# A change to a kernel

A Trainium2 kernel in Tile for eight cores. Each change is traced through the code before it is run; then its result is given, and at the end why.

## The inputs

From the reference program:

~~~python
D_MODEL = 1024
BATCH = 1
SEQ = 256
DEPTH = 2
GRID_W = 64
N_META = 16
HEAD_DIM = 64
N_Q_HEADS = D_MODEL // HEAD_DIM
N_KV_HEADS = 4
GROUP = N_Q_HEADS // N_KV_HEADS
QKV_WIDTH = (N_Q_HEADS + 2 * N_KV_HEADS) * HEAD_DIM
Q_BLOCK = 128
ROPE_AXIS = HEAD_DIM // 2
ROPE_THETA = 10000.0
D_RNN = D_MODEL
N_RG_BLOCKS = 4
RG_BW = D_RNN // N_RG_BLOCKS
CONV_W = 4
CONV_LEFT = 2
RG_C = 8.0
D_FF = 2816
N_ATTN = (DEPTH + 1) // 2
N_REC = DEPTH // 2
NORM_EPS = 1e-6
kernel_name = "hybrid_gqa_rglru_macaron_encoder"
_drawn_inputs = setup_float32
def setup_float32(seed: int = 0) -> dict:
    key = jax.random.key(0)
    ks = jax.random.split(key, 20)
    nrm = lambda k, shape, fan_in: jax.random.normal(k, shape, jnp.float32) * (fan_in ** -0.5)
    a0 = jax.random.uniform(ks[14], (N_REC, 2, D_RNN), jnp.float32, 0.9, 0.999)
    return {
        "x": jax.random.normal(ks[0], (BATCH, SEQ, D_MODEL), jnp.float32),
        "meta_tokens": jax.random.normal(ks[1], (N_META, D_MODEL), jnp.float32),
        "norm_gains": 1.0 + 0.05 * jax.random.normal(ks[2], (DEPTH, 6, D_MODEL), jnp.float32),
        "ffn_w_in": nrm(ks[3], (DEPTH, 2, D_MODEL, 2 * D_FF), D_MODEL),
        "ffn_w_out": nrm(ks[4], (DEPTH, 2, D_FF, D_MODEL), D_FF),
        "attn_w_qkv": nrm(ks[5], (N_ATTN, D_MODEL, QKV_WIDTH), D_MODEL),
        "attn_q_gain": 1.0 + 0.05 * jax.random.normal(ks[6], (N_ATTN, HEAD_DIM), jnp.float32),
        "attn_k_gain": 1.0 + 0.05 * jax.random.normal(ks[7], (N_ATTN, HEAD_DIM), jnp.float32),
        "attn_w_o": nrm(ks[8], (N_ATTN, N_Q_HEADS * HEAD_DIM, D_MODEL), N_Q_HEADS * HEAD_DIM),
        "rec_w_in": nrm(ks[9], (N_REC, D_MODEL, 2 * D_RNN), D_MODEL),
        "rec_conv_w": nrm(ks[10], (N_REC, CONV_W, D_RNN), CONV_W),
        "rec_conv_b": 0.01 * jax.random.normal(ks[11], (N_REC, D_RNN), jnp.float32),
        "rec_gate_w": nrm(ks[12], (N_REC, 2, 2, N_RG_BLOCKS, RG_BW, RG_BW), RG_BW),
        "rec_gate_b": 0.01 * jax.random.normal(ks[13], (N_REC, 2, 2, D_RNN), jnp.float32),
        "rec_lambda": jnp.log(a0) - jnp.log1p(-a0),
        "rec_w_out": nrm(ks[15], (N_REC, D_RNN, D_MODEL), D_RNN),
    }
def setup_float32(seed=0):
    import zlib
    import numpy as np
    out = dict(_drawn_inputs(seed))
    spreads = {}
    factors = {'rec_conv_b': 4.296, 'rec_gate_b': 34.252}
    for name, (base, spread) in spreads.items():
        noise = np.random.default_rng([zlib.crc32(name.encode()), seed]).standard_normal(out[name].shape)
        drawn = base * np.exp(spread * noise) if base else spread * noise
        out[name] = __import__('jax').numpy.asarray(drawn.astype(out[name].dtype))
    for name, factor in factors.items():
        out[name] = (out[name] * factor).astype(out[name].dtype)
    return out
def setup_inputs():
    return {k: jnp.asarray(v).astype(jnp.bfloat16) for k, v in setup_float32(0).items()}
~~~

## The kernel

This version passes the check below.

~~~python
import ml_dtypes
import numpy as np
import concourse.bass as bass
from concourse import mybir
AF = mybir.ActivationFunctionType
ALU = mybir.AluOpType
BF = mybir.dt.bfloat16
F32 = mybir.dt.float32
W = [12, 11, 11]
NC = len(W)
T = [8 * w for w in W]
OFF = [sum(T[:i]) for i in range(NC)]
L = 272
EPS = 1e-6
MT = [0, 128, 224]
def input_shard_spec():
    every = ("core_a", "core_b", "hbm")
    return {
        "ffn_w_out": (None, None, every, None),
        "attn_w_o": (None, every, None),
        "rec_w_out": (None, every, None),
        "rec_gate_w": (None, None, None, ("core_a", "core_b"), None, "hbm"),
    }
def _tables():
    inv = 1.0 / (10000.0 ** (np.arange(0, 32, 2, dtype=np.float32) / 32.0))
    n = np.arange(256)
    row = np.concatenate([np.zeros(16), n // 64]).astype(np.float32)
    col = np.concatenate([np.zeros(16), n % 64]).astype(np.float32)
    theta = np.concatenate([row[:, None] * inv, col[:, None] * inv], axis=-1).astype(np.float32)
    cos = np.tile(np.cos(theta).T, (4, 1)).astype(np.float32)
    sin = np.tile(np.sin(theta).T, (4, 1)).astype(np.float32)
    mats = np.zeros((128, 9, 128), np.float32)
    mats[:, 0] = np.eye(128)
    mats[:, 1] = 1.0 / 1024
    mats[:, 2] = 1.0
    rot = np.zeros((64, 64), np.float32)
    for i in range(32):
        rot[i + 32, i] = -1.0
        rot[i, i + 32] = 1.0
    blk = np.full((64, 64), 1.0 / 64)
    for h in range(2):
        s = slice(64 * h, 64 * h + 64)
        mats[s, 3, s] = blk
        mats[s, 4, s] = rot
        mats[0:64, 5, s] = blk
        mats[0:64, 6, s] = np.eye(64)
        mats[0:64, 7, s] = rot
    return np.stack([cos, sin], 1), mats.reshape(128, -1).astype(ml_dtypes.bfloat16)
def kernel(tc, ins, outs):
    nc = tc.nc
    out = outs[0]
    cs_np, mats_np = _tables()
    cs_dr = nc.inline_tensor(np.ascontiguousarray(cs_np.reshape(128, -1)), name="rope_tab")
    mats_dr = nc.inline_tensor(mats_np, name="mats_tab")
    pid = nc.sync.partition_id()
    with (
        tc.sbuf_pool(name="per", bufs=1) as per,
        tc.sbuf_pool(name="wk", bufs=1) as wk,
        tc.psum_pool(name="ps", bufs=2) as pp,
        tc.tile_pool(name="dr", bufs=1, space=bass.MemoryType.DRAM) as drp,
    ):
        def psum(tag, dt=F32):
            return pp.tile([128, 512 if dt == F32 else 1024], dt, tag=tag, name=tag, bufs=2 if tag in ("o", "s", "ga") else 1)
        dma = nc.sync.dma_start
        mats = per.tile([128, 9, 128], BF, name="mats")
        rows = per.tile([96, 128], BF, name="rows")
        rows2 = per.tile([18, 128], BF, name="rows2")
        XT = [per.tile([T[c], 1024], BF, name=f"xt{c}") for c in range(NC)]
        x, meta = ins["x"], ins["meta_tokens"]
        mats3 = mats_dr[:, :].rearrange("p (a b) -> p a b", a=9)
        adma = nc.scalar.dma_start
        adma(out=XT[0][16:T[0], :], in_=x[0, 0:T[0] - 16, :])
        adma(out=XT[0][0:16, :], in_=meta[:, :])
        adma(out=mats[:, 0:2, :], in_=mats3[:, 0:2, :])
        dma(out=rows[:], in_=ins["norm_gains"][:, :, :].rearrange("l i (f d) -> (l i f) d", d=128))
        WI, WO = {}, {}
        feed = []
        DEP = mybir.DependencyInfo(mybir.DependencyClass.Sync, mybir.DependencyReason.DATA)
        def tick(ins, n=1):
            for _ in range(n):
                if feed:
                    ds = feed.pop(0)()
                    for d in ds if isinstance(ds, list) else [ds]:
                        tc.add_manual_dep(d.ins, ins.ins.name, DEP)
        def add_wi(l, f, n=2, first=False):
            t = per.tile([128, 8, 2, 352], BF, name=f"wi{l}{f}")
            src = ins["ffn_w_in"][l, f].rearrange("(k p) n -> p k n", p=128)
            for gu in range(2):
                for k in range(0, 8, n):
                    feed.append(lambda k=k, gu=gu: dma(out=t[:, k:k + n, gu, :], in_=src[:, k:k + n, bass.ds(pid * 352 + gu * 2816, 352)]))
            WI[l, f] = t
        def add_wo(l, f):
            t = per.tile([128, 3, 1024], BF, name=f"wo{l}{f}")
            src = ins["ffn_w_out"][l, f]
            for k in range(2):
                feed.append(lambda k=k: dma(out=t[:, k, :], in_=src[128 * k:128 * k + 128, :]))
            nc.gpsimd.memset(t[0:32, 2, :], 0.0)
            feed.append(lambda: dma(out=t[32:128, 2, :], in_=src[256:352, :]))
            WO[l, f] = t
        nc.scalar.preload_act_table_set("natural_log_exp_and_others")
        def load_x(c):
            feed.append(lambda: dma(out=XT[c][:], in_=x[0, OFF[c] - 16:OFF[c] - 16 + T[c], :]))
        add_wi(0, 0)
        load_x(1)
        feed.insert(4, feed.pop())
        add_wo(0, 0)
        load_x(2)
        feed.insert(11, feed.pop())
        for d in feed:
            d()
        feed.clear()
        sel = [per.tile([128, w], BF, name=f"sel{w}") for w in (12, 11)]
        for t in sel:
            w = t.shape[1]
            dma(out=t[:], in_=mats_dr[:, bass.ds(pid * w, w)])
        SEL = [sel[0], sel[1], sel[1]]
        own = pid * 128
        half = pid % 2
        oth = ((pid // 2) * 2 + (1 - half)) * 128
        kvh = (pid // 2) * 64
        cw, cb = ins["rec_conv_w"], ins["rec_conv_b"]
        dma(out=rows2[16:17, :].rearrange("a (b c) -> a b c", b=2), in_=ins["attn_q_gain"][:, :].unsqueeze(1).to_broadcast([1, 2, 64]))
        dma(out=rows2[17:18, :].rearrange("a (b c) -> a b c", b=2), in_=ins["attn_k_gain"][:, :].unsqueeze(1).to_broadcast([1, 2, 64]))
        dma(out=rows2[0:4, :], in_=cw[0, :, bass.ds(own, 128)])
        dma(out=rows2[4:5, :], in_=cb[:, bass.ds(own, 128)])
        dma(out=rows2[5:7, :], in_=ins["rec_lambda"][0, :, bass.ds(own, 128)])
        dma(out=rows2[7:11, :], in_=ins["rec_gate_b"][0, :, :, bass.ds(own, 128)].rearrange("a b c -> (a b) c"))
        dma(out=rows2[11:15, :], in_=cw[0, :, bass.ds(oth, 128)])
        dma(out=rows2[15:16, :], in_=cb[:, bass.ds(oth, 128)])
        def F(out, in_):
            feed.append(lambda: dma(out=out, in_=in_))
        F(mats[:, 2:9, :], mats3[:, 2:9, :])
        wqkv = per.tile([128, 8, 256], BF, name="wqkv")
        qsrc = ins["attn_w_qkv"][0].rearrange("(k p) n -> p k n", p=128)
        for k in range(0, 8, 4):
            F(wqkv[:, k:k + 4, 0:128], qsrc[:, k:k + 4, bass.ds(own, 128)])
        F(wqkv[:, :, 128:192], qsrc[:, :, bass.ds(kvh + 1024, 64)])
        F(wqkv[:, :, 192:256], qsrc[:, :, bass.ds(kvh + 1280, 64)])
        cs = per.tile([128, 2, L], F32, name="cs")
        F(cs[:], cs_dr[:, :].rearrange("p (a b) -> p a b", a=2))
        w_o = per.tile([128, 1024], BF, name="w_o")
        F(w_o[:], ins["attn_w_o"][0])
        add_wi(0, 1)
        add_wo(0, 1)
        add_wi(1, 0)
        add_wo(1, 0)
        wr = per.tile([128, 8, 384], BF, name="wr")
        rsrc = ins["rec_w_in"][0].rearrange("(k p) n -> p k n", p=128)
        for i, o in enumerate((own, own + 1024, oth + 1024)):
            for k in range(0, 8, 4):
                F(wr[:, k:k + 4, 128 * i:128 * i + 128], rsrc[:, k:k + 4, bass.ds(o, 128)])
        wg = per.tile([128, 2, 4, 128], BF, name="wg")
        gsrc = ins["rec_gate_w"][0, :, :, 0].rearrange("a b i j -> i (a b) j")
        F(wg[:, 0], gsrc[bass.ds(half * 128, 128)])
        F(wg[:, 1], gsrc[bass.ds((1 - half) * 128, 128)])
        wro = per.tile([128, 1024], BF, name="wro")
        F(wro[:], ins["rec_w_out"][0])
        add_wi(1, 1)
        add_wo(1, 1)
        ident = mats[:, 0, :]
        mean1 = mats[:, 1, :]
        ones = mats[:, 2, :]
        eps = per.tile([128, 1], F32, name="eps")
        nc.vector.memset(eps[:], EPS)
        one = per.tile([128, 1], F32, name="one")
        nc.vector.memset(one[:], 1.0)
        tiny = per.tile([128, 1], F32, name="tiny")
        nc.vector.memset(tiny[:], 1e-18)
        G = per.tile([128, 96], F32, name="G")
        G2 = per.tile([128, 18], F32, name="G2")
        GP = per.tile([128, 96], F32, name="GP")
        QZ = per.tile([128, 2, L], BF, name="QZ")
        KD = per.tile([128, L], BF, name="KD")
        nc.gpsimd.memset(QZ[:], 0.0)
        V = per.tile([128, NC, 2, 128], BF, name="V")
        nc.gpsimd.memset(V[:], 1.0)
        WT = per.tile([128, 512], BF, name="WT")
        nc.vector.memset(WT[:], 0.0)
        def warm(n, tag="o"):
            p = psum(tag)
            for _ in range(n):
                nc.tensor.matmul(p[:], WT[:, 0:128], WT[:], start=True, stop=True)
        def gain(i, c, n=None):
            return G[:, 8 * i:8 * i + 8].unsqueeze(2).to_broadcast([128, 8, W[c]])
        def gpost(i, c):
            return GP[:, 8 * i:8 * i + 8].unsqueeze(2).to_broadcast([128, 8, W[c]])
        XN = [per.tile([128, 8, 8, W[c]], BF, name=f"xn{c}") for c in range(NC)]
        SEND = [per.tile([128, 8, 8, W[c]], BF, name=f"send{c}") for c in range(NC)]
        RECV = [per.tile([128, 8, 8, W[c]], BF, name=f"recv{c}") for c in range(NC)]
        FIN = [drp.tile([8, W[c], 1024], BF, name=f"fin{c}") for c in range(NC)]
        HR = [per.tile([128, 8, W[c]], F32, name=f"hr{c}") for c in range(NC)]
        def rsqrt(o, i, scale=1.0, n=128):
            ln = wk.tile(list(o.shape), F32, tag=f"ln{o.shape[-1]}_{len(o.shape)}", name="ln")
            nc.scalar.activation(ln[:], i, AF.Ln, bias=eps[:n], scale=scale)
            return nc.scalar.activation(o, ln[:], AF.Exp, scale=-0.5)
        X0 = [per.tile([128, 8, T[c]], BF, name=f"x0{c}") for c in range(NC)]
        def gains():
            pt = psum("o", BF)
            nc.tensor.transpose(pt[:, 0:96], rows[:], ident[0:96, 0:96])
            nc.vector.tensor_copy(G[:], pt[:, 0:96])
        def half_gains():
            nc.vector.tensor_copy(GP[:], G[:, 0:96])
            for l in range(2):
                for i in (1, 5):
                    s = slice(8 * (6 * l + i), 8 * (6 * l + i) + 8)
                    nc.vector.tensor_scalar_mul(GP[:, s], GP[:, s], 0.5)
        DGX = [per.tile([128, 128], BF, name=f"dgx{c}") for c in range(NC)]
        SS, PN = {}, {}
        def first_stats(c):
            n = T[c]
            junk = wk.tile([128, 1024], BF, tag="junk", name="junk")
            ss = wk.tile([128, 2], F32, tag=f"ss{c}", name="ss")
            rr = wk.tile([128, 1], F32, tag=f"rr{c}", name="rr")
            nc.scalar.activation(junk[:n, 0:512], XT[c][:, 0:512], AF.Square, accum_out=ss[:n, 0:1])
            nc.vector.tensor_tensor_reduce(junk[:n, 512:1024], XT[c][:, 512:1024], XT[c][:, 512:1024], 1.0 / 1024, EPS,
                                           ALU.mult, ALU.add, accum_out=ss[:n, 1:2])
            if c == 0:
                gains()
            SS[c] = ss, rr
        def first_rstd(c):
            n = T[c]
            ss, rr = SS[c]
            nc.scalar.activation(rr[:n], ss[:n, 0:1], AF.Ln, bias=ss[:n, 1:2], scale=1.0 / 1024)
            nc.scalar.activation(rr[:n], rr[:n], AF.Exp, scale=-0.5)
            nc.vector.tensor_scalar_mul(DGX[c][:n, :n], ident[0:n, 0:n], rr[:n])
        def first_norm(c):
            n = T[c]
            PN[c] = []
            for h in range(2):
                pt = psum("s")
                for f in range(4):
                    g = 4 * h + f
                    nc.tensor.matmul(pt[:, f * n:(f + 1) * n], XT[c][:, 128 * g:128 * g + 128], DGX[c][:n, :n], start=True, stop=True)
                PN[c].append(pt)
        def first_gain(c):
            n = T[c]
            for h, pt in enumerate(PN.pop(c)):
                nc.vector.tensor_tensor(X0[c][:, 4 * h:4 * h + 4, :], pt[:, 0:4 * n].rearrange("p (f t) -> p f t", f=4),
                                        G[:, 4 * h:4 * h + 4].unsqueeze(2).to_broadcast([128, 4, n]), ALU.mult)
        def residual(c):
            pt = psum("s")
            pw = 16
            for f in range(8):
                nc.tensor.matmul(pt[:, pw * f:pw * f + W[c]], XT[c][:, 128 * f:128 * f + 128], SEL[c][0:T[c], :], start=True, stop=True)
            nc.vector.tensor_copy(HR[c][:], pt[:, 0:8 * pw].rearrange("p (f w) -> p f w", f=8)[:, :, 0:W[c]])
        nsem = NC * 13
        with tc.collective(
            replica_groups=[list(range(8))],
            shared_outs=[t[:] for t in XN + RECV + FIN],
            sems=nsem,
        ) as cc:
            sems = list(cc.sems)
            def send_out(c):
                s = sems.pop()
                inc = cc.remote_dma_broadcast_einops(
                    RECV[c][:].rearrange("p r f w -> p r (f w)"),
                    SEND[c][:].rearrange("p r f w -> p r (f w)"),
                    remote_sem=s, rearrange="R p S f -> S p R f")
                cc.wait_inc(s, inc, acquire=[RECV[c][:]])
            def gather(c, src):
                s = sems.pop()
                inc = cc.remote_dma_broadcast_einops(
                    XN[c][:].rearrange("p r f w -> p r (f w)"),
                    src[:].rearrange("p f w -> p (f w)"),
                    remote_sem=s, repeat="R p f -> S p R f")
                cc.wait_inc(s, inc, acquire=[XN[c][:]])
            def evict(c, po, f0, nf, eng):
                dst = SEND[c][:, :, f0:f0 + nf, :].rearrange("p r f w -> p f r w")
                src = po[:, 0:nf * T[c]].rearrange("p (f r w) -> p f r w", f=nf, r=8)
                if eng == 0:
                    nc.scalar.copy(dst, src)
                else:
                    nc.vector.tensor_copy(dst, src)
            def params():
                pt = psum("o", BF)
                nc.tensor.transpose(pt[:, 0:18], rows2[:], ident[0:18, 0:18])
                nc.vector.tensor_copy(G2[:], pt[:, 0:18])
                nc.vector.memset(G2[64:128, 17:18], 1.0)
            class Item:
                pass
            def out_piece(it, g):
                c = it.c
                n = T[c]
                po = psum("o")
                for f, k in [(f, k) for ks in ((0, 1), (2,)) for f in range(4) for k in ks if k < len(it.rhs)]:
                        mm = nc.tensor.matmul(po[:, f * n:(f + 1) * n], it.lhs(k, 4 * g + f), it.rhs[k],
                                              start=(f == 0 and k == 0), stop=(f == 3 and k == len(it.rhs) - 1))
                evict(c, po, 4 * g, 4, getattr(it, "ev", (0, 1))[g])
                if g == 1:
                    send_out(c)
            def red_piece(it):
                c = it.c
                w, n = W[c], T[c]
                pm = psum(getattr(it, "rtag", "s"))
                m = pm[:, 0:n]
                for r in range(8):
                    nc.tensor.matmul(m, ident, RECV[c][:, r].rearrange("p f w -> p (f w)"), start=(r == 0), stop=(r == 7))
                m3 = m.rearrange("p (f w) -> p f w", f=8)
                it.sq = wk.tile([128, 8, w], BF, tag=f"sq{c}", name="sq")
                nc.scalar.activation(it.sq[:], m3, AF.Square)
                it.gm = wk.tile([128, 8, w], F32, tag=f"gm{c}", name="gm")
                nc.vector.tensor_tensor(it.gm[:], m3, gpost(it.ipost, c), ALU.mult)
            def t1_piece(it):
                c = it.c
                w = W[c]
                p1 = psum("s")
                for f in range(8):
                    nc.tensor.matmul(p1[:, 0:w], mean1, it.sq[:, f, :], start=(f == 0), stop=(f == 7))
                r1 = wk.tile([128, w], F32, tag=f"r1{c}", name="r1")
                rsqrt(r1[:], p1[:, 0:w])
                t = wk.tile([128, 8, w], F32, tag=f"t{c}", name="t")
                nc.vector.tensor_tensor(t[:], it.gm[:], r1[:].unsqueeze(1).to_broadcast([128, 8, w]), ALU.mult)
                it.xs = wk.tile([128, 8, w], BF, tag=f"xs{c}", name="xs")
                if it.inext is None:
                    it.xs = wk.tile([128, w, 8], BF, tag=f"xf{c}", name="xf")
                    nc.vector.tensor_tensor(it.xs[:].rearrange("p w f -> p f w"), HR[c][:], t[:], ALU.add)
                    return
                nc.vector.tensor_tensor(HR[c][:], HR[c][:], t[:], ALU.add)
            def t1b_piece(it):
                c = it.c
                w = W[c]
                if it.inext is None:
                    return
                it.sq2 = wk.tile([128, 8, w], BF, tag=f"sq2{c}", name="sq2")
                nc.scalar.activation(it.sq2[:], HR[c][:], AF.Square)
                it.hg = wk.tile([128, 8, w], F32, tag=f"hg{c}", name="hg")
                nc.vector.tensor_tensor(it.hg[:], HR[c][:], gain(it.inext, c), ALU.mult)
            def t2_piece(it):
                c = it.c
                w = W[c]
                if it.inext is None:
                    finish(c, it.xs)
                    return
                p2 = psum("s")
                for f in range(8):
                    nc.tensor.matmul(p2[:, 0:w], mean1, it.sq2[:, f, :], start=(f == 0), stop=(f == 7))
                r2 = wk.tile([128, w], F32, tag=f"r2{c}", name="r2")
                rsqrt(r2[:], p2[:, 0:w])
                nc.vector.tensor_tensor(it.xs[:], it.hg[:], r2[:].unsqueeze(1).to_broadcast([128, 8, w]), ALU.mult)
                gather(c, it.xs)
            def do(it, piece):
                k = piece[0]
                if k == "W":
                    warm(int(piece[1:]))
                elif k == "O":
                    out_piece(it, int(piece[1]))
                elif k == "R":
                    red_piece(it)
                elif k == "N":
                    first_norm(int(piece[1]))
                elif k == "n":
                    first_gain(int(piece[1]))
                elif k == "q":
                    first_rstd(int(piece[1]))
                elif k == "H":
                    residual(int(piece[1]))
                elif k == "Q":
                    first_stats(int(piece[1]))
                elif piece == "Ta":
                    t1_piece(it)
                elif piece == "Tb":
                    t1b_piece(it)
                elif piece == "T2":
                    t2_piece(it)
                else:
                    it.main(piece)
            def ffn_item(l, f, c, ipost, inext):
                it = Item()
                it.c, it.ipost, it.inext = c, ipost, inext
                n = T[c]
                wi, wo = WI[l, f], WO[l, f]
                xin = (lambda k: X0[c][:, k, :]) if (l, f) == (0, 0) else (lambda k: XN[c][:, :, k, :])
                act = wk.tile([128, 3 * n], BF, tag=f"act{c}", name="act")
                if c == 2 and f == 0:
                    it.ev = (0, 0)
                it.lhs = lambda k, fb: wo[:, k, 128 * fb:128 * fb + 128]
                it.rhs = [act[:, k * n:(k + 1) * n] for k in range(3)]
                it.ps = {}
                def main(piece):
                    gu, m = piece[0], int(piece[1])
                    if m == 0 or piece == "G2":
                        p = psum({"G0": "ga", "G2": "gb", "U0": "u"}[piece])
                        it.ps[gu] = it.ps.get(gu, []) + [p]
                    p = it.ps[gu][-1]
                    q = 0 if piece == "G2" else m
                    for k in range(8):
                        mm = nc.tensor.matmul(p[:, q * n:(q + 1) * n], wi[:, k, "GU".index(gu), MT[m]:MT[m] + 128], xin(k),
                                              start=(k == 0), stop=(k == 7))
                    if piece == "U0" and (l, f, c) != (0, 0, 0):
                        tick(mm, 4)
                    A, B = slice(0, 2 * n), slice(2 * n, 3 * n)
                    if piece == "G0":
                        it.sg = wk.tile([128, 3 * n], F32, tag=f"sg{c}", name="sg")
                        it.s2 = wk.tile([128, 3 * n], F32, tag=f"s2{c}", name="s2")
                    sg, s2 = it.sg, it.s2
                    if piece == "G1":
                        nc.scalar.activation(sg[:, A], p[:, 0:2 * n], AF.Exp, scale=-1.0)
                    elif piece == "G2":
                        nc.scalar.activation(sg[:, B], p[:, 0:n], AF.Exp, scale=-1.0)
                    elif piece == "U0":
                        for h, q, m in ((A, it.ps["G"][0], 2 * n), (B, it.ps["G"][1], n)):
                            nc.scalar.activation(sg[:, h], sg[:, h], AF.Ln, bias=one[:])
                            nc.scalar.activation(sg[:, h], sg[:, h], AF.Exp, scale=-1.0)
                            nc.vector.tensor_tensor(s2[:, h], sg[:, h], q[:, 0:m], ALU.mult)
                    elif piece == "U2":
                        nc.vector.tensor_tensor(act[:, A], s2[:, A], p[:, 0:2 * n], ALU.mult)
                        nc.vector.tensor_tensor(act[:, B], s2[:, B], p[:, B], ALU.mult)
                it.main = main
                return it
            def attn_in_item(c):
                it = Item()
                it.c = c
                n, o = T[c], OFF[c]
                def main(piece):
                    if piece == "I0":
                        it.pq = psum("ga")
                        it.sq = wk.tile([128, 2 * n], BF, tag=f"asq{c}", name="asq")
                        it.qk = wk.tile([128, 2, n], BF, tag=f"aqk{c}", name="aqk")
                        for m in range(2):
                            for k in range(8):
                                mm = nc.tensor.matmul(it.pq[:, m * n:(m + 1) * n], wqkv[:, k, 128 * m:128 * m + 128], XN[c][:, :, k, :],
                                                      start=(k == 0), stop=(k == 7))
                        tick(mm, 2)
                    qk, sq = it.qk, it.sq
                    if piece == "P1":
                        nc.scalar.activation(qk[:, 1], it.pq[:, n:2 * n], AF.Copy, scale=G2[:, 17:18])
                        nc.scalar.activation(qk[:, 0], it.pq[:, 0:n], AF.Copy, scale=G2[:, 16:17])
                        nc.scalar.activation(sq[:], it.pq[:, 0:2 * n], AF.Square)
                    elif piece == "p1":
                        it.pr = pr = psum(("u", "gb")[c % 2])
                        nc.tensor.matmul(pr[:, n:2 * n], mats[:, 6, :], qk[:, 1], start=True, stop=True)
                        nc.tensor.matmul(pr[:, 3 * n:4 * n], mats[:, 7, :], qk[:, 1], start=True, stop=True)
                        nc.tensor.matmul(pr[:, 0:n], ident, qk[:, 0], start=True, stop=True)
                        nc.tensor.matmul(pr[:, 2 * n:3 * n], mats[:, 4, :], qk[:, 0], start=True, stop=True)
                        po = psum("o")
                        it.pss = pss = po[:, 0:2 * n]
                        it.pv = pv = po[:, 256:320].bitcast(BF)
                        nc.tensor.matmul(pss[:, 0:n], mats[:, 3, :], sq[:, 0:n], start=True, stop=True)
                        nc.tensor.matmul(pss[:, n:2 * n], mats[:, 5, :], sq[:, n:2 * n], start=True, stop=True)
                        nc.tensor.transpose(pv[0:n, 0:128], qk[:, 1], ident)
                    elif piece == "P2":
                        it.rr = rr = wk.tile([128, 2 * n], F32, tag=f"arr{c}", name="arr")
                        rsqrt(rr[:], it.pss)
                        it.a = a = wk.tile([128, 2, n], F32, tag=f"aa{c}", name="aa")
                        b = wk.tile([128, 2, n], F32, tag=f"ab{c}", name="ab")
                        cosb = cs[:, 0, o:o + n].unsqueeze(1).to_broadcast([128, 2, n])
                        sinb = cs[:, 1, o:o + n].unsqueeze(1).to_broadcast([128, 2, n])
                        pr4 = it.pr[:, 0:4 * n].rearrange("p (a b n) -> p a b n", a=2, b=2)
                        nc.vector.tensor_tensor(a[:], pr4[:, 0], cosb, ALU.mult)
                        nc.vector.tensor_tensor(b[:], pr4[:, 1], sinb, ALU.mult)
                        nc.vector.tensor_tensor(a[:], a[:], b[:], ALU.add)
                    elif piece == "P3":
                        a, rr, pv = it.a, it.rr, it.pv
                        nc.vector.tensor_tensor(KD[:, o:o + n], a[:, 1], rr[:, n:2 * n], ALU.mult)
                        for h in range(2):
                            s = slice(64 * h, 64 * h + 64)
                            nc.vector.tensor_tensor(QZ[s, h, o:o + n], a[s, 0], rr[s, 0:n], ALU.mult)
                        for h in range(2):
                            nc.scalar.copy(V[0:n, c, h, 64 * h:64 * h + 64], pv[0:n, 64:128])
                        it.pv = it.pss = it.pr = it.pq = None
                it.main = main
                return it
            def core_item(c):
                it = Item()
                it.c, it.ipost, it.inext = c, 3, 4
                n, o = T[c], OFF[c]
                ob = wk.tile([128, n], BF, tag=f"ob{c}", name="ob")
                it.lhs = lambda k, fb: w_o[:, 128 * fb:128 * fb + 128]
                it.rhs = [ob[:]]
                it.dg, it.e, it.mx = [], [], []
                def main(piece):
                    h = int(piece[1])
                    if piece[0] == "S":
                        pS = psum("g" + "ab"[h])
                        mm = nc.tensor.matmul(pS[0:n, 0:L], QZ[:, h, o:o + n], KD[:], start=True, stop=True)
                        tick(mm)
                        mx = wk.tile([128, 1], F32, tag=f"mx{h}{c}", name="mx")
                        nc.vector.reduce_max(mx[0:n], pS[0:n, 0:L], axis=mybir.AxisListType.X)
                        it.mx.append(mx)
                    elif piece[0] == "D":
                        mx = it.mx[h]
                        dg = wk.tile([128, 128], BF, tag=f"dg{h}{c}", name="dg")
                        nc.vector.tensor_scalar(dg[0:n, 0:n], ident[0:n, 0:n], mx[0:n], -1.0, ALU.mult, ALU.mult)
                        it.dg.append(dg)
                    elif piece[0] == "E":
                        pT = psum("uo"[h])
                        e = wk.tile([128, NC, n], BF, tag=f"pt{h}{c}", name="pt")
                        for kc in range(NC):
                            nk, ok = T[kc], OFF[kc]
                            d = pT[0:nk, kc * n:(kc + 1) * n]
                            nc.tensor.matmul(d, KD[:, ok:ok + nk], QZ[:, h, o:o + n], start=True, stop=False)
                            mm = nc.tensor.matmul(d, ones[0:n, 0:nk], it.dg[h][0:n, 0:n], start=False, stop=True)
                        nc.scalar.activation(e[0:T[0], 0, :], pT[0:T[0], 0:n], AF.Exp, scale=0.125)
                        nc.scalar.activation(e[0:T[1], 1:3, :], pT[0:T[1], n:3 * n].rearrange("p (a n) -> p a n", a=2), AF.Exp, scale=0.125)
                        it.e.append(e)
                    else:
                        po = psum("s")
                        for h in range(2):
                            for kc in range(NC):
                                nk = T[kc]
                                mm = nc.tensor.matmul(po[:, h * n:(h + 1) * n], V[0:nk, kc, h, :], it.e[h][0:nk, kc, :], start=(kc == 0), stop=(kc == NC - 1))
                        rc = wk.tile([128, n], F32, tag=f"orc{c}", name="orc")
                        for h in range(2):
                            a, b = slice(64 * h, 64 * h + 64), slice(64 - 64 * h, 128 - 64 * h)
                            nc.scalar.activation(rc[a], po[b, h * n:(h + 1) * n], AF.Ln)
                        nc.scalar.activation(rc[:], rc[:], AF.Exp, scale=-1.0)
                        for h in range(2):
                            a = slice(64 * h, 64 * h + 64)
                            nc.vector.tensor_tensor(ob[a], rc[a], po[a, h * n:(h + 1) * n], ALU.mult)
                it.main = main
                return it
            DG = per.tile([128, 8, 128], BF, name="DG")
            c4 = per.tile([128, 2], F32, name="c4")
            nc4 = per.tile([128, 2], F32, name="nc4")
            nc8 = per.tile([128, 2], F32, name="nc8")
            hb = per.tile([128, 4], F32, name="hb")
            la = per.tile([128, 2], F32, name="la")
            XR = per.tile([128, 2, L + 3], BF, name="XR")
            XC = per.tile([128, 2, L], BF, name="XC")
            GE = per.tile([128, L], F32, name="GE")
            TG = per.tile([128, 4, L], F32, name="TG")
            TA = per.tile([128, 2, L], F32, name="TA")
            AA = per.tile([128, 2, L], F32, name="AA")
            BB = per.tile([128, 2, L], F32, name="BB")
            SQ = per.tile([128, 2, L], F32, name="SQ")
            HS = per.tile([128, 2, L], F32, name="HS")
            Y = per.tile([128, L], BF, name="Y")
            def rec_lam():
                lam = G2[:, 5:7]
                nc.scalar.activation(la[:], lam, AF.Abs)
                nc.scalar.activation(la[:], la[:], AF.Exp, scale=-1.0)
                nc.scalar.activation(la[:], la[:], AF.Ln, bias=one[:])
                nc.scalar.activation(c4[:], lam, AF.Relu, scale=-1.0)
            def rec_setup(c):
                if c == 0:
                    for j in range(4):
                        nc.vector.tensor_scalar_mul(DG[:, j, :], ident, G2[:, j:j + 1])
                elif c == 1:
                    for j in range(4):
                        nc.vector.tensor_scalar_mul(DG[:, 4 + j, :], ident, G2[:, 11 + j:12 + j])
                else:
                    nc.vector.tensor_tensor(c4[:], c4[:], la[:], ALU.add)
                    nc.vector.tensor_scalar_mul(c4[:], c4[:], 4.0)
                    nc.vector.tensor_scalar_mul(nc4[:], c4[:], -1.0)
                    nc.vector.tensor_scalar_mul(nc8[:], c4[:], -2.0)
                    nc.vector.tensor_scalar_mul(hb[:], G2[:, 7:11], 0.5)
                    nc.gpsimd.memset(XR[:, :, 0:2], 0.0)
                    nc.gpsimd.memset(XR[:, :, L + 2:L + 3], 0.0)
            GR = per.tile([128, L], F32, name="GR")
            def rec_in_item(c):
                it = Item()
                it.c = c
                n, o = T[c], OFF[c]
                def main(piece):
                    i = int(piece[1])
                    if i == 0:
                        it.p = psum("ga")
                    elif i == 2:
                        it.p = psum("s")
                    m = (1, 2, 0)[i]
                    for k in range(8):
                        mm = nc.tensor.matmul(it.p[:, m * n:(m + 1) * n], wr[:, k, 128 * m:128 * m + 128], XN[c][:, :, k, :],
                                              start=(k == 0), stop=(k == 7))
                    tick(mm)
                    if m == 2:
                        nc.vector.tensor_copy(XR[:, :, 2 + o:2 + o + n], it.p[:, n:3 * n].rearrange("p (a n) -> p a n", a=2))
                    elif m == 0:
                        nc.vector.tensor_copy(GR[:, o:o + n], it.p[:, 0:n])
                it.main = main
                return it
            rng = [(0, T[0] + T[1] - 1), (T[0] + T[1] - 1, L)]
            GT = per.tile([128, L], F32, name="GT")
            def rec_conv(c):
                a, b = rng[c]
                n = b - a
                p = psum(("u", "gb")[c])
                for i in range(2):
                    for j in range(4):
                        nc.tensor.matmul(p[:, i * n:(i + 1) * n], DG[:, 4 * i + j, :], XR[:, i, a + j:b + j], start=(j == 0), stop=(j == 3))
                for i in range(2):
                    nc.vector.tensor_scalar_add(XC[:, i, a:b], p[:, i * n:(i + 1) * n], G2[:, (4, 15)[i]:(5, 16)[i]])
            def rec_gate(c):
                a, b = rng[c]
                n = b - a
                qs = [psum("o"), psum("o")]
                for g in (0, 2, 1, 3):
                    for i in range(2):
                        nc.tensor.matmul(qs[g % 2][:, (g // 2) * n:(g // 2 + 1) * n], wg[:, i, g, :], XC[:, i, a:b], start=(i == 0), stop=(i == 1))
                for g in (0, 2, 1, 3):
                    nc.scalar.activation(TG[:, g, a:b], qs[g % 2][:, (g // 2) * n:(g // 2 + 1) * n], AF.Tanh, scale=0.5, bias=hb[:, g:g + 1])
            def rec_s(c):
                a, b = rng[c]
                for d in range(2):
                    nc.vector.tensor_scalar(AA[:, d, a:b], TG[:, 2 * d, a:b], c4[:, d:d + 1], c4[:, d:d + 1], ALU.mult, ALU.add)
            def rec_tau():
                nc.scalar.activation(TA[:], AA[:], AF.Tanh)
                nc.scalar.activation(SQ[:], AA[:], AF.Exp, scale=-2.0)
                nc.vector.scalar_tensor_tensor(SQ[:], SQ[:], 1.0, TA[:], ALU.add, ALU.mult)
            def rec_gelu1(a, b):
                nc.vector.tensor_tensor(GT[:, a:b], GR[:, a:b], GR[:, a:b], ALU.mult)
                nc.vector.tensor_scalar(GT[:, a:b], GT[:, a:b], 0.044715, 1.0, ALU.mult, ALU.add)
                nc.vector.tensor_tensor(GT[:, a:b], GT[:, a:b], GR[:, a:b], ALU.mult)
            def rec_gelu2():
                nc.scalar.activation(GT[:], GT[:], AF.Tanh, scale=0.7978845608028654)
            def rec_gelu3():
                nc.vector.scalar_tensor_tensor(GE[:], GT[:], 1.0, GR[:], ALU.add, ALU.mult)
            def rec_u(c):
                a, b = rng[c]
                for d in range(2):
                    nc.vector.scalar_tensor_tensor(BB[:, d, a:b], TG[:, 2 * d + 1, a:b], 1.0, XC[:, 0, a:b], ALU.add, ALU.mult)
            def rec_ab():
                for d in range(2):
                    nc.scalar.activation(SQ[:, d], SQ[:, d], AF.Sqrt)
                nc.scalar.preload_act_table_set("natural_log_exp_and_others")
                nc.vector.tensor_tensor(BB[:, 0, :], BB[:, 0, :], SQ[:, 0, :], ALU.mult)
                nc.vector.tensor_tensor_scan(HS[:, 0, :], AA[:, 0, :], BB[:, 0, :], 0.0, ALU.mult, ALU.add)
                nc.gpsimd.tensor_tensor(BB[:, 1, :], BB[:, 1, :], SQ[:, 1, :], ALU.mult)
            def rec_item(c):
                it = Item()
                it.c, it.ipost, it.inext = c, 9, 10
                it.ev = (0, 0) if c else (0, 1)
                it.lhs = lambda k, fb: wro[:, 128 * fb:128 * fb + 128]
                a, b = OFF[c], OFF[c] + T[c]
                it.rhs = [Y[:, a:b]]
                def main(piece):
                    rv = lambda t: t[:, 1, a:b][:, ::-1]
                    nc.vector.tensor_tensor_scan(rv(HS), rv(AA), rv(BB),
                                                 0.0 if c == NC - 1 else HS[:, 1, b:b + 1], ALU.mult, ALU.add)
                    hs = wk.tile([128, T[c]], F32, tag=f"hs{c}", name="hs")
                    nc.vector.tensor_tensor(hs[:], HS[:, 0, a:b], HS[:, 1, a:b], ALU.add)
                    nc.vector.scalar_tensor_tensor(Y[:, a:b], hs[:], 0.25, GE[:, a:b], ALU.mult, ALU.mult)
                it.main = main
                return it
            late = []
            def finish(c, xs):
                w = W[c]
                ot = wk.tile([8 * w, 128], BF, tag=f"ot{c}", name="ot")
                pt = psum("gb", BF)
                nc.tensor.transpose(pt[0:8 * w, 0:128], xs[:].rearrange("p w f -> p (w f)"), ident)
                done = nc.scalar.copy(ot[:], pt[0:8 * w, 0:128])
                s = sems.pop()
                inc = cc.remote_dma_broadcast_einops(FIN[c][:].rearrange("r w (f d) -> r (w f) d", f=8), ot[:], remote_sem=s, repeat="R p f -> S R p f")
                cc.wait_inc(s, inc, acquire=[FIN[c][:]])
                lo = 16 if c == 0 else 0
                def store():
                    return dma(out=out[0, OFF[c] - 16 + lo:OFF[c] - 16 + T[c], :], in_=FIN[c][:].rearrange("r w d -> (r w) d")[lo:T[c], :])
                if c == 1:
                    late.append(store)
                    return
                for st in late:
                    if c == 0:
                        tc.add_manual_dep(st().ins, done.ins.name, DEP)
                store()
            C = list(range(NC))
            hist = []
            def slot(it, pat):
                hist.append(it)
                for tok in pat.split():
                    d = tok.count("'")
                    do(hist[-1 - d], tok.rstrip("'"))
            FF = "G0 Ta'' O0' O1' Tb'' G1 T2'' G2 U0 U1 U2 R'"
            F1 = "Ta'' Tb'' G0 G1 R' T2'' G2 Ta' Tb' U0 U1 U2 T2'"
            F2 = "G0 O0' O1' G1 G2 U0 U1 U2 R'"
            E = mybir.EngineType
            with tc.manual_schedule(engines={E.PE, E.Activation, E.DVE, E.SP}):
                warm(6)
                first_stats(0)
                first_rstd(0)
                warm(2)
                first_norm(0)
                first_gain(0)
                warm(2)
                first_stats(1)
                first_rstd(1)
                slot(ffn_item(0, 0, 0, 1, 2), "G0 G1 G2 N1 n1 U0 U1 U2")
                hist[-1].ev = (0, 0)
                slot(ffn_item(0, 0, 1, 1, 2), "Q2 G0 G1 G2 q2 O0' O1' U0 N2 U1 U2 n2 H0 H1 H2")
                half_gains()
                slot(ffn_item(0, 0, 2, 1, 2), "G0 R'' G1 Ta'' O0' O1' Tb'' G2 T2'' U0 U1 U2 R'")
                params()
                who = {"f": hist[-2], "g": hist[-1]}
                who.update({str(c): attn_in_item(c) for c in C})
                for tok in ("gO0 fTa gO1 fTb 0I0 fT2 0P1 0p1 0P2 gR 0P3 1I0 gTa 1P1 1W2 gTb gT2 1p1 1P2 1P3 1W7 "
                            "2I0 2P1 2p1 2W1 2P2 2P3 2W1").split():
                    do(who[tok[0]], tok[1:])
                    if tok == "1P3":
                        rec_lam()
                cores = [core_item(c) for c in C]
                cores[0].rtag = "ga"
                hist += cores
                for tok in ("0S0 0S1 0D0 0D1 1S0 0E0 1S1 0E1 1D0 1D1 2S0 1E0 2S1 2D0 2D1 0V0 1E1 0W2 0O0 0O1 2E0 1V0 2E1 0W3 1O0 1O1 "
                            "2V0 0R 0Ta 2O0 2O1 0Tb 1R 0T2 0W1 1Ta 0W1 2R 1Tb 0W4").split():
                    do(cores[int(tok[0])], tok[1:])
                slot(ffn_item(0, 1, 0, 5, 6), "G0 T2'' G1 Ta' G2 U0 Tb' U1 U2 T2'")
                slot(ffn_item(0, 1, 1, 5, 6), F2)
                slot(ffn_item(0, 1, 2, 5, 6), FF)
                for c in C:
                    slot(ffn_item(1, 0, c, 7, 8), FF)
                    rec_setup(c)
                slot(rec_in_item(0), "O0' Ta'' O1' Tb'' I0 I1 T2'' I2 W3 R' Ta' Tb'")
                slot(rec_in_item(1), "I0 W4 T2'' I1 I2")
                nc.scalar.preload_act_table_set("exp_and_others")
                rec_conv(0)
                slot(rec_in_item(2), "I0 I1")
                rec_gate(0)
                rec_conv(1)
                rec_s(0)
                rec_gate(1)
                rec_s(1)
                slot(hist.pop(), "I2")
                warm(24)
                rec_gelu1(0, L)
                rec_tau()
                for d in range(2):
                    nc.scalar.activation(AA[:, d], AA[:, d], AF.Exp, scale=-1.0)
                rec_gelu2()
                nc.scalar.preload_act_table_set("sqrt_and_others")
                rec_u(0)
                rec_u(1)
                rec_gelu3()
                rec_ab()
                recs = [rec_item(c) for c in C]
                hist += recs[::-1]
                for tok in ("2Y0 2O0 2O1 0W1 1Y0 1O0 1O1 0W1 0Y0 0O0 0O1 2R 0W1 2Ta 0W1 1R 2Tb 0W1 0R 2T2 1Ta 0W1 1Tb 0W1").split():
                    do(recs[int(tok[0])], tok[1:])
                slot(ffn_item(1, 1, 2, 11, None), "G0 T2'' G1 Ta' G2 U0 Tb' U1 U2 T2'")
                slot(ffn_item(1, 1, 1, 11, None), F2)
                slot(ffn_item(1, 1, 0, 11, None), "G0 O0' Ta'' O1' G1 G2 U0 U1 U2 T2''")
                slot(None, "O0' O1' R'' W1 Ta'' W1 R' T2'' Ta' W2 T2'")
~~~

## The check

Each version is built for the chip and then run in the instruction-level simulator with its race detector on. The run must end, and the outputs must be finite and agree with the reference within bounds. A version can fail by a data race, a semaphore race, a deadlock, NaN or inf, wrong values, a read of memory that it has not written, or a refusal by the build. The simulator fills memory that was never written with NaN and refuses most reads of bytes that still belong to an earlier tile. Tile gives a tile its slot at its first write; tiles of one tag take their slots in the order in which the code first writes them, while other ready work may be reordered; a deadlock over slots is found when the kernel is built.

## Change 1, to the kernel above

~~~diff
--- before.py
+++ after.py
@@ -674,9 +674,9 @@
                 first_rstd(1)
                 slot(ffn_item(0, 0, 0, 1, 2), "G0 G1 G2 N1 n1 U0 U1 U2")
                 hist[-1].ev = (0, 0)
-                slot(ffn_item(0, 0, 1, 1, 2), "Q2 G0 G1 G2 q2 O0' O1' U0 N2 U1 U2 n2 H0 H1 H2")
+                slot(ffn_item(0, 0, 1, 1, 2), "Q2 G0 G1 q2 G2 O0' O1' N2 n2 U0 U1 U2 W2")
                 half_gains()
-                slot(ffn_item(0, 0, 2, 1, 2), "G0 R'' G1 Ta'' O0' O1' Tb'' G2 T2'' U0 U1 U2 R'")
+                slot(ffn_item(0, 0, 2, 1, 2), "G0 W1 R'' G1 Ta'' O0' O1' Tb'' G2 H0 H1 T2'' H2 U0 U1 U2 R'")
                 params()
                 who = {"f": hist[-2], "g": hist[-1]}
                 who.update({str(c): attn_in_item(c) for c in C})
~~~

### Trace

1. The diff has two hunks, both in scheduling strings.
   - Slot of `ffn_item(0, 0, 1, 1, 2)`: `q2` moves ahead of `G2`. `N2` and `n2` move ahead of `U0`, touching PSUM tag `s`, `DGX[2]` and `X0[2]`. `H0 H1 H2` leave, and `W2` (tag `o`) is appended.
   - Slot of `ffn_item(0, 0, 2, 1, 2)`: `W1` (tag `o`) follows `G0`. `H0 H1` come after `G2`, and `H2` after `T2''`. These use tag `s` and write `HR[0]`, `HR[1]` and `HR[2]`.

2. `q2` before `G2`. `first_rstd(2)` reads `ss, rr = SS[c]`, which `Q2` sets at the head of the same string. It writes `rr` and `DGX[2]`, and `N2` reads `DGX[2]` later. G2's matmuls use tag `gb` and `X0[1]`, which share nothing with it. X0[1] was filled by `n1` in the previous slot. This closes.

3. `N2 n2` before `U0`. `first_norm(2)` takes two tiles of tag `s`, which has `bufs=2`. Does anything still hold them? The earlier users are the two tiles of `N1`, read by `n1` in the first slot, so both can be released. `n2` reads the new pair with VectorE. Each half holds 4 × 88 = 352 fp32 columns, inside a bank of 512. `X0[2]` is therefore written before the third slot's `G0` reads `X0[c][:, k, :]`. This closes.

4. `W2` and `W1`. `warm` allocates one tile of tag `o` (two buffers) and writes it with `WT`, which was memset near the top. In the second slot it follows `O0' O1'`, whose `evict` calls read their tiles. In the third, `W1` precedes `O0' O1'`. A warm tile has no reader, so its matmuls finish and the slot is free; TensorE order covers the next matmul into it. No circular wait appears.

5. The `s` sequence in the third slot. It runs R'' (`pm`), Ta'' (`p1`), H0, H1, T2'' (`p2`), H2, R'. Each tile is read by ScalarE or VectorE in the piece that allocates it: `rsqrt(r1[:], p1...)`, or `tensor_copy(HR[c][:], pt...)`. Two buffers suffice with no cycle. In `residual`, `SEL` and `XT` were loaded by the early DMAs, and `pw * f + W[c]` reaches 112 + 12 = 124 columns at most.

6. Who writes `HR[c]` before its first read? The only initialising line is in `residual`: `nc.vector.tensor_copy(HR[c][:], pt[...]...)`. The first reader is in `t1_piece`: `nc.vector.tensor_tensor(HR[c][:], HR[c][:], t[:], ALU.add)`, taken because `inext` is 2 and not None.
   - `slot` does `hist.append(it)` and then `do(hist[-1 - d], ...)`. In the third slot `hist` is [item 0, item 1, item 2], so a token with two quotes goes to item 0.
   - The string runs `G0 W1 R'' G1 Ta'' O0' O1' Tb'' G2 H0 ...`. `Ta''` therefore calls `t1_piece` with c = 0, and `H0` comes four tokens later.

7. Could scheduling restore the order? The region is `tc.manual_schedule(engines={E.PE, E.Activation, E.DVE, E.SP})`, and both instructions are on VectorE. The add is traced first. Dependencies follow traced accesses, so the later `tensor_copy` into `HR[0]` waits for the add and for `Tb''`, not the reverse. No earlier `residual(0)` remains: the old `H0` was in the string that lost it, and no other line writes `HR[0]` before.

8. Following the data: the add reads 8 × 12 fp32 values per partition that nothing has written, which the simulator holds as NaN. `Tb''` squares `HR[0]` and multiplies it by the gain into `hg`. `T2''` forms `xs` and `gather(0, xs)` broadcasts it into `XN[0]` on all cores. `H0` then writes the plain residual over `HR[0]`, which also drops the first FFN's contribution from the residual stream.

9. The other two chunks. Item 1's `Ta` is `fTa` in the attention list, after `H1`. Item 2's is `gTa`, after `H2`. Both are initialised in time, so only chunk 0 is at fault.

10. Weighing: the tag, bank and operand checks closed. The read of `HR[0]` by `Ta''` ahead of `H0` is certain on every schedule, and it comes before any consequence for outputs. NaN downstream and a lost residual term are results of that read. The forecast is a failure by a read of never-written memory.

Verdict before the run: it reads memory that it has not written, or goes out of bounds (chance of passing: 2 in 100).

### Result

The version read memory that it had not written, or went out of bounds.

~~~text
concourse.bass_interp.WorkerFailure: Worker process crashed during simulation: 1 (exit code 1), 2 (exit code 1), 3 (exit code 1), 4 (exit code 1), 5 (exit code 1), 6 (exit code 1), 7 (exit code 1), 8 (exit code 1)
Worker 1 raised RuntimeError: Attempt to read data for sbuf tensor hr0_189 (id: 47) accessed memory that's uninitialized
(The other workers' errors are in this exception's `raised`, and on stderr.)
~~~

## Trying a fix

Step 6 found this fault. In worker 1's line, `hr0_189` is `HR[0]`: 189 and id 47 are labels, and the uninitialised read is the add in `Ta''`, ahead of `H0`. A repair has to put `H0` before `Ta''`; `H1` and `H2` can stay.

~~~diff
--- before.py
+++ after.py
@@ -677,5 +677,5 @@
                 slot(ffn_item(0, 0, 1, 1, 2), "Q2 G0 G1 q2 G2 O0' O1' N2 n2 U0 U1 U2 W2")
                 half_gains()
-                slot(ffn_item(0, 0, 2, 1, 2), "G0 W1 R'' G1 Ta'' O0' O1' Tb'' G2 H0 H1 T2'' H2 U0 U1 U2 R'")
+                slot(ffn_item(0, 0, 2, 1, 2), "G0 W1 H0 R'' G1 Ta'' O0' O1' Tb'' G2 H1 T2'' H2 U0 U1 U2 R'")
                 params()
                 who = {"f": hist[-2], "g": hist[-1]}
~~~

`H0` now fills `HR[0]` before the add of `Ta''`, and VectorE keeps that order. `H1` still precedes `fTa` and `H2` precedes `gTa`. The tag `s` order becomes `N2`'s pair, `H0`, `R''`, `Ta''`, each tile read in or just after its own piece, so two buffers close without a cycle. `XT[0]` and `SEL[0]` are loaded early, and no space is added. A second hidden fault is possible but unlikely. Chance of passing: 95 in 100.

The patched version passed the check.

The run confirms that `H0` ahead of `Ta''` cures the fault; the patched version was not run on a chip. It gives up only the late place of `H0`, and puts it ahead of `R''` and `G1`, which the fault does not require: directly before `Ta''`, or at the end of the second slot, would also precede the first read. `H1`, `H2`, `W1` and `W2` keep the change's places.

## Why change 1 failed

The deciding rule, no read before a write, comes from the check and the message; the order comes from the code. The message does not print the instruction. Before the change, `H0 H1 H2` ended the second slot's string, ahead of every `Ta''`.

A chip would be harmed: by the code, the add would take whatever the SBUF bytes held, and the late `H0` would overwrite the sum, dropping the first FFN's term from chunk 0.

The trace in hindsight. The forecast was right. Steps 6 and 7 decided it: the token order, then the VectorE program order that keeps it. Step 6 has one miscount: "`H0` comes four tokens later" is false, since after `Ta''` come `O0'`, `O1'`, `Tb''`, `G2`, then `H0`, five later. Step 1 has the diff in "two hunks"; it is one hunk with two changed lines. Step 8 has an order wrong: `H0` stands before `T2''` in the string, so it does not come after the `gather`. This leaves the outcome as stated, because `T2''` reads `sq2` and `hg`, which `Tb''` had already formed. The result confirms that an uninitialized read of chunk 0's tile stops the run; step 8's NaN and lost residual were not run. Step 10 calls the lost residual term a result of that read, which is false: by the code it would come from the late write of `H0` over the sum, whatever the add had read. Step 4's finding of no circular wait over the tag `o` tiles is borne out: a deadlock over slots is found at the build, and the failing version reached the simulation. The patched version keeps `W2` and `W1` where the change put them, and passes.

To carry over. When a schedule string is reordered, resolve each quoted token to its item and check that the piece which first writes a persistent tile, here `H0` for `HR[0]`, still precedes the first piece that reads it, here `Ta''`.
